# A change to a kernel

A Trainium2 kernel in raw Bass. Each change is traced through the code before it is run; then its result is given, and at the end why.

## The inputs

From the reference program:

~~~python
D_MODEL = 1024
BATCH = 1
SEQ = 256
DEPTH = 1
CTX_LEN = 256
GRID_W = 64
A_HEADS = 4
A_DK = 128
A_DV = 128
A_KW = A_HEADS * A_DK
A_VW = A_HEADS * A_DV
A_CHUNK = 64
B_WIDTH = 512
HYENA_ORDER = 2
HYENA_SHORT = 3
HYENA_EMB = 33
HYENA_BANDS = (HYENA_EMB - 1) // 2
HYENA_FFN = 64
HYENA_FAST_DECAY = 0.3
HYENA_SLOW_DECAY = 1.5
HYENA_TARGET = 1e-2
HYENA_SHIFT = 0.05
HYENA_L1_EPS = 1e-6
D_FF = 2816
N_MOD = 9
RMS_EPS = 1e-6
COL_V = 0
COL_FFW = COL_V + A_VW
COL_FBW = COL_FFW + A_KW
COL_Q = COL_FBW + A_KW
COL_G = COL_Q + A_KW
COL_HY = COL_G + A_VW
COL_MERGE = COL_HY + 3 * B_WIDTH
IN_COLS = COL_MERGE + 2 * D_MODEL
DEPTH_2 = 2
Q_BLOCK = 128
RET_CHUNK = 128
NORM_EPS = 1e-6
DIFF_HEADS = 4
DIFF_HEAD_DIM = 64
DIFF_V_DIM = 2 * DIFF_HEAD_DIM
DIFF_WIDTH = DIFF_HEADS * DIFF_V_DIM
PARTIAL_ROT_DIM = DIFF_HEAD_DIM // 4
PARTIAL_ROPE_THETA = 500000.0
RET_HEADS = 4
RET_KEY_DIM = 128
RET_VAL_DIM = 128
RET_WIDTH = RET_HEADS * RET_VAL_DIM
RET_ROPE_THETA = 10000.0
def setup_inputs(seed=0):
    out = dict(first_inputs(seed))
    for name, value in second_inputs(seed + 1).items():
        if name != "x":
            out[name + "_2"] = value
    return out
def setup_inputs(seed=0):
    import zlib
    import numpy as np
    out = dict(_drawn_inputs(seed))
    spreads = {}
    factors = {'ctx': 7.348,
     'c_ctx': 5.254,
     'hgrn_lb_logits': 8.0,
     'hyena_conv_b': 5.967,
     'hyena_freq1': 4.463,
     'hyena_freq2': 6.006,
     'diff_q_norm_2': 8.0,
     'diff_k_norm_2': 8.0,
     'diff_lam_q2_2': 8.0,
     'diff_subln_2': 5.293,
     'ret_group_norm_2': 7.334,
     'gqa_q_norm_2': 8.0,
     'gqa_k_norm_2': 8.0}
    for name, (base, spread) in spreads.items():
        noise = np.random.default_rng([zlib.crc32(name.encode()), seed]).standard_normal(out[name].shape)
        drawn = base * np.exp(spread * noise) if base else spread * noise
        out[name] = __import__('jax').numpy.asarray(drawn.astype(out[name].dtype))
    for name, factor in factors.items():
        out[name] = (out[name] * factor).astype(out[name].dtype)
    return out
~~~

## The kernel

This version passes the check below. Parts that the changes do not touch are left out, as marked.

~~~python
import math
from contextlib import ExitStack
import numpy as np
import concourse.bass as bass
from concourse import mybir
F32 = mybir.dt.float32
F32R = mybir.dt.float32r
U8 = mybir.dt.uint8
ALU = mybir.AluOpType
ACT = mybir.ActivationFunctionType
AX = mybir.AxisListType.X
ds = bass.ds
P = 128
T = 256
TT = T // P
D = 1024
KD = D // P
DFF, MLP = 2816, 4096
KFF, KMLP = DFF // P, MLP // P
HEADS = 4
LAYERS = 2
PANEL = 2048
COLS = PANEL // KD
ROWK = PANEL // D
SLOTS = 4
UNROLL = 4
LEVELS = (64, 32, 16, 8, 4, 2, 1)
# ... lines 28 to 35 left out
N_UP, N_DOWN, N_BR, N_OUT = DFF // P, DFF // (P * ROWK), 512 // (P * ROWK), D // (P * ROWK)
G_MOD = 0
G_UP1 = G_MOD + N_MOD
G_DOWN1 = G_UP1 + N_UP
G_WIN = G_DOWN1 + N_DOWN
G_PA = G_WIN + N_WIN
G_PB = G_PA + N_BR
G_OUT1 = G_PB + N_BR
G_UP2 = G_OUT1 + N_OUT
G_DOWN2 = G_UP2 + N_UP
G_LAYER = G_DOWN2 + N_DOWN
N_PROJ, N_MIN, N_MOUT = 30, MLP // COLS, MLP // (P * ROWK)
O_BR = N_PROJ
O_OUT = O_BR + 3 * N_BR
O_MIN = O_OUT + N_OUT
O_MOUT = O_MIN + N_MIN
# ... lines 52 to 54 left out
R_DOWN1 = 0
R_PA = R_DOWN1 + N_DOWN
R_PB = R_PA + N_BR
R_OUT1 = R_PB + N_BR
R_DOWN2 = R_OUT1 + N_OUT
R_LAYER = R_DOWN2 + N_DOWN
RO_BR = 0
RO_OUT = RO_BR + 3 * N_BR
RO_MOUT = RO_OUT + N_OUT
R_PER_LAYER = RO_MOUT + N_MOUT
assert PER_LAYER % UNROLL == 0 and R_PER_LAYER % 2 == 0
def columns(*sizes):
    out, at = {}, 0
# ... lines 68 to 81 left out
def shape_constants():
    f4 = np.float32
# ... lines 84 to 99 left out
    pos = np.arange(T, dtype=f4)
# ... lines 101 to 125 left out
    for n, h in enumerate(LEVELS):
        same = (p[:, None] // (2 * h)) == (p[None] // (2 * h))
        first = (p // h) % 2 == 0
        masks[:, n] = same & first[:, None] & ~first[None]
        masks[:, len(LEVELS) + n] = same & ~first[:, None] & first[None]
    masks[:, -1] = np.eye(P)
    quarter = D // 4
    omega = (1.0 / (f4(10000.0) ** (np.arange(quarter, dtype=f4) / f4(quarter)))).astype(f4)
    rows = T // 64
    ar = np.arange(rows, dtype=f4)[:, None] * omega
# ... lines 136 to 144 stand in the diff
        w = 2 * np.pi * ((t[:, None] * f[None]) % n) / n
        im = -np.sin(w)
        im[:, 0] = np.cos(np.pi * t)
        return np.concatenate([np.cos(w), im], 1)
# ... lines 149 to 164 left out
    z = np.concatenate([tt[:, None], np.cos(ang), -np.sin(ang)], -1).astype(f4)
    zT = np.zeros((P, T), f4)
    zT[:33] = z.T
    def flat(x):
        return np.ascontiguousarray(np.asarray(x, f4).reshape(P, -1))
    return {
# ... lines 171 to 177 stand in the diff
    }
def build(nc, stream, xT, ctxT, vec1, vec2, lbrow, hyw, mats, tabs, masks, posemb, hyc, window, zT, spectra, out):
    with ExitStack() as ctx:
# ... lines 181 to 185 left out
        whi, wlo = (sb(n, [P, 2, PANEL], F32R) for n in ("whi", "wlo"))
        xhi, xlo = (sb(n, [P, KD, 2 * T], F32R) for n in ("xhi", "xlo"))
        ahi, alo = (x[:, 0:2 * ROWK].rearrange("p (r k) t -> p r k t", k=ROWK) for x in (xhi, xlo))
        h = sb("h", [P, KD, T])
        big = sb("big", [P, 50, T])
        bigf = big[:].rearrange("p c t -> p (c t)")
# ... lines 192 to 197 left out
        ones = sb("ones", [P, P])
# ... lines 199 to 203 left out
        ws = sb("ws", [P, 10880])
        ps = ctx.enter_context(nc.psum_tensor("ps", [P, 8, 512], F32))
        def W(at, *shape):
            n = int(np.prod(shape))
            v = ws[:, at:at + n]
            if len(shape) == 2:
                v = v.rearrange("p (a b) -> p a b", b=shape[1])
            if len(shape) == 3:
                v = v.rearrange("p (a b c) -> p a b c", b=shape[1], c=shape[2])
            if len(shape) == 4:
                v = v.rearrange("p (a b c d) -> p a b c d", b=shape[1], c=shape[2], d=shape[3])
            return v
# ... lines 216 to 224 left out
            return v2[:, a:a + n]
        def mt(name):
            a = MATS[name][0]
# ... lines 228 to 234 stand in the diff
        Vc = W(1024, TT, 512)
        sc = [W(2048, TT, 512), W(3072, TT, 512)]
        lrow = W(4096, 2, 1024)
        lgc = W(6144, TT, 512)
        XC = [W(1024, HEADS * TT, P + 1), W(2056, HEADS * TT, P + 1)]
        S = W(3088, TT, HEADS, T)
# ... lines 241 to 265 left out
        DQ, DK, GQ, GK, RQ, RK, RG, GT = 0, 4, 8, 12, 14, 18, 22, 26
# ... lines 267 to 287 left out
        def hid_src(t):
            if t == T:
                return lambda i: big[:, ds(i * ROWK, ROWK), :]
            return lambda i: big[:, ds(i * (2 * ROWK), 2 * ROWK), :].rearrange("p (k b) t -> p k (b t)", b=2)
        def chunk_src(c0):
            return lambda i: big[:, ds(i * ROWK + c0, ROWK), :]
# ... lines 294 to 303 left out
        N_FIRST = 8
# ... lines 305 to 312 left out
        per = {}
        def lsem(name, n=0):
            s = sem(name)
            per[name] = n
            return s
# ... lines 318 to 321 left out
        panel_used = sem("panel_used")
        act_hi = sem("act_hi")
# ... lines 324 to 327 left out
        x_in = sem("x_in")
# ... lines 329 to 334 left out
        v2_in = lsem("v2_in", 1)
# ... lines 336 to 338 left out
        dve_link = lsem("dve_link", DVE_LINKS)
        act_link = lsem("act_link", ACT_LINKS)
        c_silu, c_split, c_zero = sem("c_silu"), sem("c_split"), sem("c_zero")
        mod_copied, mod_turned, mod_added = sem("mod_copied"), sem("mod_turned"), sem("mod_added")
        cols_set = sem("cols_set")
        h_set = sem("h_set")
# ... lines 345 to 350 stand in the diff
        lb_diff, lb_sig, lb_set = sem("lb_diff"), sem("lb_sig"), sem("lb_set")
        cf_done, cln_done, ck_done, csum_done, cdec_done, ckey_done, cst_done, cst_out = (
# ... lines 353 to 363 left out
        gate_done = lsem("gate_done", 6)
        gate1_done = sem("gate1_done")
        gate1_on = sem("gate1_on")
        gate_on = lsem("gate_on", 4)
        proj_out = lsem("proj_out", N_PROJ)
        lam_mul, lam_mm, lam_exp, lam_set = (lsem("lam_" + n, 1) for n in ("mul", "mm", "exp", "set"))
        rp_sq, rp_sum, rp_rs = (lsem("rp_" + n, 4) for n in ("sq", "sum", "rs"))
        rp_n, rp_rot, rp_done = lsem("rp_n", 4), lsem("rp_rot", 6), lsem("rp_done", 6)
        sc_mm, sc_max, sc_exp, sc_w, sc_turn, sc_wT = (lsem("sc_" + n, 16) for n in ("mm", "max", "exp", "w", "turn", "wT"))
        pv_mm, pv_out = lsem("pv_mm", 8), lsem("pv_out", 8)
        rt_arg, rt_dec, rt_mm, rt_mul, rt_pv, rt_out = (lsem("rt_" + n, 4) for n in ("arg", "dec", "mm", "mul", "pv", "out"))
        sub_sq, sub_sum, sub_rs, sub_done = (lsem("sub_" + n, 1) for n in ("sq", "sum", "rs", "done"))
        gn_mean, gn_cen, gn_sq, gn_sum, gn_rs, gn_done = (
# ... lines 377 to 382 stand in the diff
            phase = first[1] if isinstance(first, tuple) else first
            g0 = first[0] if isinstance(first, tuple) else first
            if count >= 2 * UNROLL:
                with eng.Fori(0, count // UNROLL) as i:
                    for j in range(UNROLL):
                        body(i * UNROLL + j, g0 + (i * UNROLL + j), (phase + j) % UNROLL)
            else:
                for j in range(count - count % UNROLL):
                    body(j, g0 + j, (phase + j) % UNROLL)
            for j in range(count - count % UNROLL, count):
                body(j, g0 + j, (phase + j) % UNROLL)
        def layer_panel(l, off):
            return (l * PER_LAYER + (G_LAYER + off), G_LAYER + off)
        block = ctx.enter_context(nc.Block())
        @block.sync
        def _(sp):
# ... lines 399 to 409 left out
            sp.wait_ge(layer_done, 4 * (1 + LAYERS))
# ... lines 411 to 413 left out
        def _(pool):
            pool.wait_ge(const_set, 3)
            def high(g, s, turn, n=PANEL):
                pool.wait_ge(landed[s], (turn + 1) * 16)
                if not isinstance(g, int) or g >= 2:
                    pool.wait_ge(panel_used, g - 1)
# ... lines 420 to 433 left out
        def _(dve):
# ... lines 435 to 445 left out
            def low(g, s, halved=False):
# ... lines 447 to 449 left out
                if not isinstance(g, int) or g >= 2:
                    dve.wait_ge(panel_used, g - 1)
# ... lines 452 to 455 left out
            def part_low(src, r, r_phase, t):
                dve.wait_ge(act_hi, r + 1)
                v.tensor_tensor(alo[:, r_phase % 2, :, 0:t], src, ahi[:, r_phase % 2, :, 0:t].bitcast(F32),
                                ALU.subtract).then_inc(act_lo, 1)
            def row_stage(first, n, src, r0, r_phase, t, last=True, begun=False):
                if not begun:
                    part_low(src(0), r0, r_phase, t)
                g0, phase = first if isinstance(first, tuple) else (first, first)
                def body(i, g, s):
                    low(g + 1, (s + 1) % SLOTS)
                    part_low(src(i + 1), r0 + (i + 1), r_phase + (s - phase) % UNROLL + 1, t)
                panel_loop(dve, first, n - 1, body)
                if last:
                    low(g0 + n, (phase + n) % SLOTS)
                return g0 + n
            def norm_step(k, n, src, gain, shift, dst0, l=None):
                val = (lambda c: at(norm_hi, l, c, base=5 * KD)) if l is not None else (lambda c: c)
                tmp = bigf[:, 4096:4096 + KD * T].rearrange("p (k t) -> p k t", t=T)
                if k == 0:
                    dve.wait_ge(rstd_done, n + 1 if l is None else at(rstd_done, l, n + 1, base=6))
# ... lines 476 to 490 left out
            def residual(out0, end, add):
                for b in range(4):
                    if b < 3:
                        dve.wait_ge(sums_out, out0 + (b + 1))
                    else:
                        dve.wait_ge(panel_used, end)
                    add(b)
            v.memset(ones[:], 1.0).then_inc(const_set, 1)
# ... lines 499 to 506 left out
            def gcol(n):
                return lambda k: gains[:, n, k:k + 1]
            def mcolumn(n, who):
                return lambda k: mcol[:, 8 * n + k, who:who + 1]
# ... lines 511 to 547 left out
            def mod_group(i, beside=lambda j: None):
# ... lines 549 to 553 left out
                v.tensor_tensor(mcol[:, ds(i * 8, 8), :], ps[:, 4, 0:16].rearrange("p (c b) -> p c b", b=2),
                                m1("mod_b", 0, 72)[:, ds(i * 8, 8)].unsqueeze(2).to_broadcast([P, 8, 2]), ALU.add
                                ).then_inc(mod_added, 1)
            low(0, 0, True)
            for i in range(3):
# ... lines 559 to 566 stand in the diff
            mod_group(3)
            dve.wait_ge(cols_set, 2)
            for n, src, g0 in ((0, h, 4), (1, hc, 6)):
                for half in range(2):
                    def beside(j):
                        norm_step(4 * half + j, n, src, gcol(n), mcolumn(0, n), n * T)
                        if half and j == 3:
                            norm_step(KD, n, src, gcol(n), mcolumn(0, n), n * T)
# ... lines 575 to 579 left out
            for n, (m, who) in enumerate(((2, 0), (2, 1), (8, 0))):
                v.tensor_scalar(gains[:, 5 + n], mod(m, who), 0.5, None, ALU.mult).then_inc(cols_set, 1)
            dve.wait_ge(cols_set, 8)
# ... lines 583 to 588 stand in the diff
                    v.tensor_tensor(hid, hid, ps[:, bank, 0:t], ALU.mult).then_inc(hid_done, 1)
# ... lines 590 to 596 stand in the diff
                    last = v.scalar_tensor_tensor(hc[:, k], ps[:, k, T:2 * T], gains[:, 6, k:k + 1], hc[:, k], ALU.mult,
                                                  ALU.add)
                last.then_inc(h_set, 1)
            residual(0, G_DOWN1 + N_DOWN, down1)
            norm(2, h, gcol(2), mcolumn(3, 0), 0)
            norm(3, hc, gcol(3), mcolumn(3, 1), T)
# ... lines 603 to 720 left out
            def convolve(c0, c1):
                for c in range(c0, c1):
                    src = big[:, HY + c]
# ... lines 724 to 767 left out
            dve.wait_ge(panel_used, G_PA + N_BR)
# ... lines 769 to 774 left out
            def gated(b):
                one, two = flatc(MG + 2 * b, 2), flatc(MG + 8 + 2 * b, 2)
                step(v.tensor_tensor(two, two, ps[:, 4 + b], ALU.mult))
                v.tensor_tensor(one, one, two, ALU.add).then_inc(gate1_done, 1)
                if b == 1:
# ... lines 780 to 798 stand in the diff
                if k % 2:
                    last.then_inc(layer_done, 1)
            with dve.Fori(0, LAYERS) as l:
                link[0], link[1] = l, 0
                first = layer_panel(l, 0)
                low(first[0], first[1] % SLOTS)
# ... lines 805 to 884 left out
                rl = l * R_PER_LAYER + R_LAYER
# ... lines 886 to 920 left out
                dve.wait_ge(panel_used, branch_end(0))
# ... lines 922 to 930 left out
                dve.wait_ge(panel_used, branch_end(1))
# ... lines 932 to 939 left out
                def gated_last(b):
# ... lines 941 to 943 left out
                    if b == 1:
                        part_low(chunk_src(GT)(0), rl + RO_OUT, R_LAYER + RO_OUT, T)
                residual(at(sums_out, l, 0, base=12), branch_end(2), gated_last)
                end = row_stage(layer_panel(l, O_OUT), N_OUT, chunk_src(GT), rl + RO_OUT, R_LAYER + RO_OUT, T, begun=True)
                def add_res_done(b):
                    two = h[:, 2 * b:2 * b + 2].rearrange("p c t -> p (c t)")
                    v.tensor_tensor(two, two, ps[:, 4 + b], ALU.add).then_inc(res_done, 1)
# ... lines 951 to 961 stand in the diff
        def _(act):
            a = nc.scalar
# ... lines 964 to 978 left out
            def squares(n, src, b):
                sq = bigf[:, (n % 2) * 2048:(n % 2) * 2048 + 2048].rearrange("p (k t) -> p k t", t=T)
                a.activation(sq[:, 2 * b:2 * b + 2], src[:, 2 * b:2 * b + 2], ACT.Square).then_inc(sq_done, 1)
            def norm_rms(n, bank, l=None):
                act.wait_ge(sum_done, n + 1 if l is None else at(sum_done, l, n + 1, base=6))
                rms(rstd[:, n % 2], ps[:, bank, 0:T], D, 0, step if l is None else lstep).then_inc(rstd_done, 1)
            def norm_high(k, n, shift, dst0, l=None):
                tmp = bigf[:, 4096:4096 + KD * T].rearrange("p (k t) -> p k t", t=T)
                c = n * KD + k + 1
                act.wait_ge(norm_scaled, at(norm_scaled, l, c, base=5 * KD) if l is not None else c)
                bias = {} if shift is None else {"bias": shift(k)}
                a.activation(xhi[:, k, dst0:dst0 + T], tmp[:, k], ACT.Identity, **bias).then_inc(norm_hi, 1)
            def norm_parts(n, shift, dst0, l=None):
                for k in range(KD):
# ... lines 993 to 1019 stand in the diff
            a.activation(scol[:, 0:2 * KD], m1("c", 0, 2 * KD), ACT.Silu).then_inc(c_silu, 1)
            act.wait_ge(c_silu, 1)
            act.wait_ge(c_zero, 1)
            a.activation(cst[:, 0:4 * KD].rearrange("p (k b) -> p k b", b=4)[:, :, 0:2],
                         scol[:, 0:2 * KD].rearrange("p (k b) -> p k b", b=2), ACT.Identity).then_inc(c_silu, 1)
# ... lines 1025 to 1039 left out
            def high(g, s, turn):
                act.wait_ge(landed[s], (turn + 1) * 16)
                if not isinstance(g, int) or g >= 2:
                    act.wait_ge(panel_used, g - 1)
                a.activation(whi[:, s % 2, PANEL // 2:], landing[:, s, PANEL // 2:], ACT.Identity).then_inc(hi_act, 1)
            def mod_group(i, beside=lambda j: None):
                for j in range(UNROLL):
                    act.wait_ge(panel_used, i * UNROLL + (G_MOD + j + 1))
                    a.activation(mrow[0:4, j], ps[0:4, j % 2, 0:COLS], ACT.Identity).then_inc(mod_copied, 1)
# ... lines 1049 to 1056 left out
            act.wait_ge(x_in, 48)
            act.wait_ge(const_set, 3)
            for b in range(4):
                act.wait_ge(h_set, b + 1)
# ... lines 1061 to 1068 left out
            for n, g0 in ((0, 4), (1, 6)):
                for half in range(2):
                    mod_group(g0 + half, lambda j: norm_high(4 * half + j, n, mcolumn(0, n), n * T))
            mod_group(8)
            spill(1)
            act.wait_ge(mod_turned, N_MOD)
            act.dma_start(ws[:, 4096:6144], lbrow).then_inc(lb_in, 16)
            act.dma_start(mask_in, masks).then_inc(mask_landed, 16)
# ... lines 1077 to 1084 stand in the diff
                squares(2, h, b)
                squares(3, hc, b)
            norm_rms(2, 0)
            norm_rms(3, 1)
            norm_parts(2, mcolumn(3, 0), 0)
            norm_parts(3, mcolumn(3, 1), T)
            def win(i):
                act.wait_ge(panel_used, G_WIN + i + 1)
                two = ps[:, i % 4 if i < N_FIRST else 4 + i % 2].rearrange("p (u n) -> p u n", n=COLS)
# ... lines 1094 to 1097 left out
                elif i < 6:
                    d, half = divmod(i - 2, 2)
# ... lines 1100 to 1111 left out
            for d in range(2):
# ... lines 1113 to 1121 left out
                a.activation(s0[d], ps[:, 2 + d].rearrange("p (g e) -> p g e", e=P), ACT.Identity).then_inc(cst_out, 1)
# ... lines 1123 to 1127 left out
            for m, (d, n) in enumerate(levels[:-1]):
                act.wait_ge(lv_diff, m + 1)
                if n < len(LEVELS):
                    first, second = halves(EMf[m % 2], LEVELS[n])
                    a.activation(second, second, ACT.Exp)
                    a.activation(first, first, ACT.Exp, scale=-1.0).then_inc(lv_exp, 1)
# ... lines 1134 to 1153 left out
            for o in range(2):
                act.wait_ge(turn_done, o + 1)
                a.activation(uT, ps[:, 0:2], ACT.Identity).then_inc(uT_done, 1)
# ... lines 1157 to 1162 left out
            row_stage(G_PB, N_BR, chunk_src(ZC[0]), R_PB, T)
            row_stage(G_OUT1, N_OUT, chunk_src(MG), R_OUT1, T, lambda i: act.wait_ge(gate1_done, 1 + i + 1))
            log_exp()
            for b in range(4):
                act.wait_ge(h_set, 8 + b + 1)
                squares(4, h, b)
# ... lines 1169 to 1176 stand in the diff
                squares(5, h, b)
            norm_rms(5, 7)
            with act.Fori(0, LAYERS) as l:
                link[0], link[1] = l, 0
                log_exp()
                for b in range(4):
# ... lines 1183 to 1189 stand in the diff
                act.wait_ge(lam_mm, at(lam_mm, l, 1))
                a.activation(scol[:, 38:40], ps[:, 5, 0:2], ACT.Exp).then_inc(lam_exp, 1)
                act.wait_ge(tab_in, 16)
                dests = ((VD, 0), (VD, 1), (VR, 0), (VR, 1), (VG, 0))
                def projected(i):
                    act.wait_ge(panel_used, l * PER_LAYER + (G_LAYER + i + 1))
                    two = ps[:, i % 2].rearrange("p (u n) -> p u n", n=COLS)
# ... lines 1197 to 1246 left out
                def retained(f):
                    act.wait_ge(rt_pv, at(rt_pv, l, f + 1))
                    a.activation(big[:, RQ + f], ps[:, 1, 0:T], ACT.Identity).then_inc(rt_out, 1)
# ... lines 1250 to 1269 left out
                def branch_high(n, i):
                    g, j = O_BR + n * N_BR + i, R_LAYER + RO_BR + n * N_BR + i
                    act.wait_ge(panel_used, layer_panel(l, g)[0] - 1)
                    a.activation(ahi[:, j % 2, :, 0:T], chunk_src(BRANCHES[n][0])(i), ACT.Identity).then_inc(act_hi, 1)
# ... lines 1274 to 1300 left out
                mfirst = layer_panel(l, O_MIN)
                def relu2(i, g, s):
                    j = (s - mfirst[1]) % UNROLL
                    act.wait_ge(panel_used, g + 1)
                    a.activation(rtmp[j % 2], ps[:, j], ACT.Relu).then_inc(relu_done, 1)
# ... lines 1306 to 1314 stand in the diff
            mm = nc.tensor.matmul
            def product(out, w_hi, w_lo, x_hi, x_lo, first, last):
                mm(out, w_hi, x_hi, start=first, stop=False, skip_group_check=True)
                mm(out, w_hi, x_lo, start=False, stop=False, skip_group_check=True)
                return mm(out, w_lo, x_hi, start=False, stop=last, skip_group_check=True)
            def feature_panel(s, outs, x0, t):
# ... lines 1321 to 1326 left out
            def token_panel(s, outs, x0, n):
                for u, out in enumerate(outs):
                    for k in range(KD):
                        x = slice(x0 + u * P, x0 + (u + 1) * P)
# ... lines 1331 to 1337 stand in the diff
                        ins = product(out, whi[:, s % 2, w], wlo[:, s % 2, w], ahi[:, r % 2, k, 0:t], alo[:, r % 2, k, 0:t],
# ... lines 1339 to 1344 stand in the diff
                    pe.wait_ge(norm_lo, base + (k + 1))
                    for c, (out, opens) in enumerate(outs):
                        w = slice(k * COLS, (k + 1) * COLS) if token else slice(k * COLS + c * P, k * COLS + (c + 1) * P)
                        x = slice(x0 + c * P, x0 + (c + 1) * P) if token else slice(x0, x0 + t)
                        a = whi[:, s % 2, w], wlo[:, s % 2, w]
# ... lines 1350 to 1380 stand in the diff
                    pe.wait_ge(lo_done, g + 1)
# ... lines 1382 to 1388 stand in the diff
                    last.then_inc(panel_used, 1)
                for i in range(UNROLL):
                    one(i, g0 + i, (g0 + i) % UNROLL, False)
                panel_loop(pe, g0 + UNROLL, N_UP - UNROLL, lambda i, g, s: one(i + UNROLL, g, s, True))
# ... lines 1393 to 1405 left out
            def filter_step(q):
                if q == F_MLP:
                    pe.wait_ge(hy_in, 64)
                    mm(ps[0:64, 5, 0:T], hw1, zfeat[0:33], start=True, stop=True).then_inc(fl_mm, 1)
                if q == F_MLP + 2:
                    pe.wait_ge(fl_sin, 1)
                    mm(ps[0:64, 5, 0:T], hw2, h2[0:64], start=True, stop=True).then_inc(fl_mm, 1)
# ... lines 1413 to 1441 left out
            def mod_group(i):
                for j in range(UNROLL):
# ... lines 1444 to 1449 left out
                    last.then_inc(panel_used, 1)
                    if j:
                        turn(i, j - 1)
                    filter_step(i * UNROLL + j)
                turn(i, UNROLL - 1)
# ... lines 1455 to 1476 stand in the diff
                if i >= 4:
                    pe.wait_ge(win_out, i - 3 if i < N_FIRST else i - 1)
                bank = i % 4 if i < N_FIRST else 4 + i % 2
                if i >= 6:
                    last = feature_panel(s, halves_of(bank), 0, T)
                else:
# ... lines 1483 to 1485 left out
                    if i == 0:
                        streamed(s, opened([ps[:, bank, 0:COLS], ps[:, bank, COLS:2 * COLS]]), 0, COLS, 2 * KD, token=True)
                        streamed(s, opened(both), T, COLS, 3 * KD, token=True).then_inc(panel_used, 1)
# ... lines 1489 to 1494 left out
                last.then_inc(panel_used, 1)
# ... lines 1496 to 1498 left out
            for d, order in enumerate(("after", "before")):
# ... lines 1500 to 1506 left out
                mm(ps[:, near], ones[:], lgc[:, far], start=False, stop=True).then_inc(csum_done, 1)
# ... lines 1508 to 1553 left out
            for o in range(2):
# ... lines 1555 to 1568 left out
                for m in range(4):
                    if m % 2 == 0:
                        pe.wait_ge(pf_done, 2 * o + m // 2 + 1)
                    for c in range(4):
                        f = (Pf, Pi)[m // 2][:, m % 2, c * P:(c + 1) * P]
                        last = mm(halves_of(6 + c // 2)[c % 2], f, idft[:, m], start=m == 0 and c % 2 == 0, stop=m == 3,
                                  skip_group_check=True)
# ... lines 1576 to 1588 stand in the diff
                    pe.wait_ge(lo_done, l * PER_LAYER + (G_LAYER + i + 1))
                    if i >= 2:
                        pe.wait_ge(proj_out, at(proj_out, l, i - 1))
# ... lines 1592 to 1599 left out
                    last.then_inc(panel_used, 1)
# ... lines 1601 to 1694 left out
                rl = l * R_PER_LAYER + R_LAYER
# ... lines 1696 to 1698 left out
                def retention_squares():
                    pe.wait_ge(gn_sq, at(gn_sq, l, 1))
                    for x in range(4):
                        last = mm(halves_of(4 + x // 2)[x % 2], ones[:], nsq[:, x], start=True, stop=True)
                    last.then_inc(gn_sum, 1)
                branch_stage(0, between=retention_squares)
# ... lines 1705 to 1712 stand in the diff
                    if not isinstance(i, int) or i >= 4:
                        pe.wait_ge(relu_done, at(relu_done, l, 0) + (i - 3))
# ... lines 1715 to 1727 stand in the diff
    return w.reshape(KD, P, n, COLS).transpose(2, 1, 0, 3).reshape(n, P, PANEL)
def _row_panels(w):
    n = w.shape[0] // (P * ROWK)
    return w.reshape(n, ROWK, P, D).transpose(0, 2, 1, 3).reshape(n, P, PANEL)
# ... lines 1732 to 1741 left out
def kernel(**inputs):
# ... lines 1743 to 1746 left out
    def first(name):
# ... lines 1748 to 1752 left out
    at = np.cumsum([0, 512, 512, 512, 512, 512, 512, 512, 512, 128, 128, 3072])
# ... lines 1754 to 1796 left out
~~~

## The check

Each version is built for the chip and then run in the instruction-level simulator with its race detector on. The run must end, and the outputs must be finite and agree with the reference within bounds. A version can fail by a data race, a semaphore race, a deadlock, NaN or inf, wrong values, a read of memory that it has not written, or a refusal by the build. The simulator fills memory that was never written with NaN and refuses most reads of bytes that still belong to an earlier tile. The race detector takes semaphore waits and drains, with what follows from them, as order. Queue order serves between TensorE's matmuls and transposes, except in the row-tile case below; on another engine it does not order a compute instruction's write after an earlier compute instruction's read, whatever the distance. It also counts as data races, when nothing orders them, two engines on one PSUM bank and 32-partition quadrant, reads included; two matmuls from different row tiles of one tiling mode into one bank and quadrant; and two Pool instructions in which different Q7 cores both read or both write the same 16 partitions, the cores being counted from each operand's start partition. A wait on an engine's compute instruction covers its earlier compute instructions. Most reads of SBUF or PSUM bytes last written under another tensor's name are refused, padding included.

## Change 1, to the kernel above

~~~diff
--- before.py
+++ after.py
@@ -136,9 +136,9 @@
     ac = np.arange(64, dtype=f4)[:, None] * omega
     er = np.concatenate([np.sin(ar), np.cos(ar)], -1)
     ec = np.concatenate([np.sin(ac), np.cos(ac)], -1)
-    emb = np.concatenate([np.broadcast_to(er[:, None], (rows, 64, D // 2)),
-                          np.broadcast_to(ec[None], (rows, 64, D // 2))], -1).reshape(T, D).astype(f4)
-    posemb = emb.T.reshape(KD, P, T).transpose(1, 0, 2)
+    half = KD // 2
+    posemb = np.concatenate([er.T.reshape(half, P, rows).transpose(1, 0, 2).reshape(P, -1),
+                             ec.T.reshape(half, P, 64).transpose(1, 0, 2).reshape(P, -1)], 1).astype(f4)
     n = 2 * T
     f = np.arange(T)
     def dft(t):
@@ -171,7 +171,7 @@
         "mats": np.concatenate([mats[k] for k in MATS], 1),
         "tabs": np.concatenate([tabs[k] for k in TABS], 1),
         "masks": np.ascontiguousarray(masks.reshape(P, -1)),
-        "posemb": flat(posemb),
+        "posemb": np.ascontiguousarray(posemb),
         "hyc": np.concatenate([flat(hyc[k]) for k in HYC], 1),
         "window": flat(window),
         "zT": zT,
@@ -228,7 +228,9 @@
             return mat[:, a:a + P]
         ident = mt("ident")
         hc = W(0, KD, T)
-        pos = W(2048, KD, T)
+        POS = (KD // 2) * (T // 64 + 64)
+        pos_row = W(2048, KD // 2, T // 64)
+        pos_col = W(2048 + (KD // 2) * (T // 64), KD // 2, 64)
         mrow = W(4096, UNROLL, COLS)
         mask_in = W(6144, (2 * len(LEVELS) + 1) * P)
         Vx = W(0, TT, 512)
@@ -345,6 +347,7 @@
         sums_out = lsem("sums_out", 9)
         sq_done, sum_done, rstd_done = lsem("sq_done", 8), lsem("sum_done", 2), lsem("rstd_done", 2)
         norm_scaled, norm_hi, norm_lo = lsem("norm_scaled", 16), lsem("norm_hi", 16), lsem("norm_lo", 16)
+        x_free = lsem("x_free", 1)
         silu_done, hid_done = sem("silu_done"), sem("hid_done")
         res_done = lsem("res_done", 4)
         win_out = sem("win_out")
@@ -377,6 +380,8 @@
             lsem("gn_" + n, 1) for n in ("mean", "cen", "sq", "sum", "rs", "done"))
         relu_done, m_done = lsem("relu_done", N_MIN), lsem("m_done", N_MIN)
         layer_done = lsem("layer_done", 4)
+        def following(s, l, c, base=0):
+            return at(s, l, c + per[s.name], base)
         def at(s, l, c, base=0):
             return l * per[s.name] + (base + c)
         def panel_loop(eng, first, count, body):
@@ -559,8 +564,11 @@
                 mod_group(i)
             dve.wait_ge(x_in, 48)
             for b in range(4):
-                v.tensor_tensor(h[:, 2 * b:2 * b + 2], h[:, 2 * b:2 * b + 2], pos[:, 2 * b:2 * b + 2], ALU.add
-                                ).then_inc(h_set, 1)
+                for k in (2 * b, 2 * b + 1):
+                    grid = h[:, k].rearrange("p (r c) -> p r c", c=64)
+                    add = pos_row[:, k].unsqueeze(2) if k < KD // 2 else pos_col[:, k - KD // 2].unsqueeze(1)
+                    last = v.tensor_tensor(grid, grid, add.to_broadcast([P, T // 64, 64]), ALU.add)
+                last.then_inc(h_set, 1)
             dve.wait_ge(mod_added, 1 + 2)
             for n, (m, who) in enumerate(((1, 0), (1, 1))):
                 v.tensor_scalar(gains[:, n], mod(m, who), 1.0, None, ALU.add).then_inc(cols_set, 1)
@@ -583,6 +591,9 @@
             def up_stage(g0, which, t, last=True):
                 def body(i, g, s):
                     low(g + 1, (s + 1) % SLOTS)
+                    if isinstance(i, int) and i == N_UP - 1:
+                        r0 = (R_DOWN1, R_DOWN2)[which]
+                        part_low(hid_src(t)(0), r0, r0, t)
                     dve.wait_ge(silu_done, which * KFF + i + 1)
                     hid = hid_chunk(i, t)
                     bank = 2 * ((s - g0) % UNROLL) + 1
@@ -590,7 +601,7 @@
                 panel_loop(dve, g0, N_UP, body)
             up_stage(G_UP1, 0, 2 * T)
             dve.wait_ge(hid_done, KFF)
-            row_stage(G_DOWN1, N_DOWN, hid_src(2 * T), R_DOWN1, R_DOWN1, 2 * T)
+            row_stage(G_DOWN1, N_DOWN, hid_src(2 * T), R_DOWN1, R_DOWN1, 2 * T, begun=True)
             def down1(b):
                 for k in (2 * b, 2 * b + 1):
                     v.scalar_tensor_tensor(h[:, k], ps[:, k, 0:T], gains[:, 5, k:k + 1], h[:, k], ALU.mult, ALU.add)
@@ -780,19 +791,19 @@
                     part_low(chunk_src(MG)(0), R_OUT1, R_OUT1, T)
             residual(3, G_PB + N_BR, gated)
             row_stage(G_OUT1, N_OUT, chunk_src(MG), R_OUT1, R_OUT1, T, begun=True)
-            def scaled_add(col):
+            def scaled_add(col, b0):
                 def add(b):
                     for k in (2 * b, 2 * b + 1):
-                        last = v.scalar_tensor_tensor(h[:, k], ps[:, k // 2, (k % 2) * T:(k % 2 + 1) * T], col(k), h[:, k],
+                        last = v.scalar_tensor_tensor(h[:, k], ps[:, b0 + b, (k % 2) * T:(k % 2 + 1) * T], col(k), h[:, k],
                                                       ALU.mult, ALU.add)
                     last.then_inc(h_set, 1)
                 return add
-            residual(6, G_OUT1 + N_OUT, scaled_add(mcolumn(5, 0)))
+            residual(6, G_OUT1 + N_OUT, scaled_add(mcolumn(5, 0), 0))
             norm(4, h, gcol(4), mcolumn(6, 0), 0)
             up_stage(G_UP2, 1, T)
             dve.wait_ge(hid_done, 2 * KFF)
-            row_stage(G_DOWN2, N_DOWN, hid_src(T), R_DOWN2, R_DOWN2, T, last=False)
-            residual(9, G_DOWN2 + N_DOWN, scaled_add(gcol(7)))
+            row_stage(G_DOWN2, N_DOWN, hid_src(T), R_DOWN2, R_DOWN2, T, last=False, begun=True)
+            residual(9, G_DOWN2 + N_DOWN, scaled_add(gcol(7), 4))
             dve.wait_ge(rstd_done, 6)
             for k in range(KD):
                 last = v.scalar_tensor_tensor(h[:, k], h[:, k], m1("final", k), rstd[:, 1], ALU.mult, ALU.mult)
@@ -951,11 +962,12 @@
                 residual(at(sums_out, l, 3, base=12), end, add_res_done)
                 norm(1, h, lambda k: m2("mlp_norm", k), None, 0, l)
                 low_stage(layer_panel(l, O_MIN), N_MIN)
-                dve.wait_ge(m_done, at(m_done, l, N_MIN))
-                end = row_stage(layer_panel(l, O_MOUT), N_MOUT, chunk_src(0), rl + RO_MOUT, R_LAYER + RO_MOUT, T, last=False)
+                part_low(chunk_src(0)(0), rl + RO_MOUT, R_LAYER + RO_MOUT, T)
+                end = row_stage(layer_panel(l, O_MOUT), N_MOUT, chunk_src(0), rl + RO_MOUT, R_LAYER + RO_MOUT, T, last=False,
+                                begun=True)
                 def add_layer_done(b):
                     two = h[:, 2 * b:2 * b + 2].rearrange("p c t -> p (c t)")
-                    v.tensor_tensor(two, two, ps[:, b], ALU.add).then_inc(layer_done, 1)
+                    v.tensor_tensor(two, two, ps[:, 4 + b], ALU.add).then_inc(layer_done, 1)
                 residual(at(sums_out, l, 6, base=12), end, add_layer_done)
             assert link[1] == per["dve_link"], link[1]
         @block.scalar
@@ -993,27 +1005,37 @@
                     norm_high(k, n, shift, dst0, l)
             def mcolumn(n, who):
                 return lambda k: mcol[:, 8 * n + k, who:who + 1]
+            def first_high(src, r_phase, t, free):
+                act.wait_ge(x_free, free)
+                a.activation(ahi[:, r_phase % 2, :, 0:t], src(0), ACT.Identity).then_inc(act_hi, 1)
             def up_stage(g0, which, t):
                 def body(i, g, s):
+                    if isinstance(i, int) and i == N_UP - 1:
+                        act.wait_ge(hid_done, which * KFF + ROWK)
+                        first_high(hid_src(t), (R_DOWN1, R_DOWN2)[which], t, which + 1)
                     act.wait_ge(panel_used, g + 1)
                     a.activation(hid_chunk(i, t), ps[:, 2 * ((s - g0) % UNROLL), 0:t], ACT.Silu).then_inc(silu_done, 1)
                 panel_loop(act, g0, N_UP, body)
-            def row_stage(first, n, src, r_phase, t, ready=None):
-                phase = first[1] if isinstance(first, tuple) else first
+            def row_stage(first, n, src, r_phase, t, ready=None, begun=False):
+                g0, phase = first if isinstance(first, tuple) else (first, first)
+                skip = 1 if begun else 0
                 def body(i, g, s):
                     if ready is not None:
-                        ready(i)
+                        ready(i + skip)
                     act.wait_ge(panel_used, g - 1)
-                    r = (r_phase + (s - phase) % UNROLL) % 2
-                    a.activation(ahi[:, r, :, 0:t], src(i), ACT.Identity).then_inc(act_hi, 1)
-                panel_loop(act, first, n, body)
+                    j = (r_phase + (s - phase) % UNROLL) % 2
+                    a.activation(ahi[:, j, :, 0:t], src(i + skip), ACT.Identity).then_inc(act_hi, 1)
+                rest = (g0 + skip, phase + skip) if isinstance(first, tuple) else first + skip
+                panel_loop(act, rest, n - skip, body)
+            def hid_ready(which):
+                return lambda i: act.wait_ge(hid_done, i * ROWK + (which * KFF + ROWK))
             act.dma_start(mat[:], mats).then_inc(small_in, 16)
             act.dma_start(hyin[0:64], hyw).then_inc(hy_in, 16)
             act.dma_start(zfeat, zT).then_inc(hy_in, 16)
             act.dma_start(hwindow.rearrange("p u c -> p (u c)"), window).then_inc(hy_in, 16)
             act.dma_start(ws[:, FILT:FILT + 2048], hyc[:, 0:2048]).then_inc(hy_in, 16)
             act.dma_start(h[:].rearrange("p k t -> p (k t)"), xT).then_inc(x_in, 16)
-            act.dma_start(ws[:, 2048:4096], posemb).then_inc(x_in, 16)
+            act.dma_start(ws[:, 2048:2048 + POS], posemb).then_inc(x_in, 16)
             act.dma_start(ws[:, 0:2048], ctxT).then_inc(x_in, 16)
             act.dma_start(v2all[:], vec2.rearrange("l p n -> p l n")).then_inc(small_in, 16)
             act.wait_ge(vec_in, 16)
@@ -1077,8 +1099,7 @@
             act.dma_start(dft.rearrange("p u f -> p (u f)"), hyc[:, 0:1024]).then_inc(dft_in, 16)
             act.wait_ge(kf_out, 32)
             up_stage(G_UP1, 0, 2 * T)
-            act.wait_ge(hid_done, KFF)
-            row_stage(G_DOWN1, N_DOWN, hid_src(2 * T), R_DOWN1, 2 * T)
+            row_stage(G_DOWN1, N_DOWN, hid_src(2 * T), R_DOWN1, 2 * T, hid_ready(0), begun=True)
             log_exp()
             for b in range(4):
                 act.wait_ge(h_set, 4 + b + 1)
@@ -1169,8 +1190,7 @@
             norm_rms(4, 6)
             norm_parts(4, mcolumn(6, 0), 0)
             up_stage(G_UP2, 1, T)
-            act.wait_ge(hid_done, 2 * KFF)
-            row_stage(G_DOWN2, N_DOWN, hid_src(T), R_DOWN2, T)
+            row_stage(G_DOWN2, N_DOWN, hid_src(T), R_DOWN2, T, hid_ready(1), begun=True)
             log_exp()
             for b in range(4):
                 act.wait_ge(h_set, 12 + b + 1)
@@ -1183,7 +1203,7 @@
                     act.wait_ge(layer_done, at(layer_done, l, b + 1))
                     squares(0, h, b)
                 a.activation(v2[:].unsqueeze(1), v2all[:, ds(l, 1), :], ACT.Identity).then_inc(v2_in, 1)
-                norm_rms(0, 6, l)
+                norm_rms(0, 1, l)
                 norm_parts(0, None, 0, l)
                 act.wait_ge(v2_in, at(v2_in, l, 1))
                 a.activation(scol[:, 48:56], m2("decay", 0, 8), ACT.Exp)
@@ -1306,9 +1326,17 @@
                     act.wait_ge(relu_done, at(relu_done, l, 1) + i)
                     a.activation(big[:, ds(i * 2, 2), :].rearrange("p c t -> p (c t)"), rtmp[j % 2], ACT.Square
                                  ).then_inc(m_done, 1)
-                panel_loop(act, mfirst, N_MIN, relu2)
-                act.wait_ge(m_done, at(m_done, l, N_MIN))
-                row_stage(layer_panel(l, O_MOUT), N_MOUT, chunk_src(0), R_LAYER + RO_MOUT, T)
+                panel_loop(act, mfirst, N_MIN - UNROLL, relu2)
+                for i in range(N_MIN - UNROLL, N_MIN):
+                    if i == N_MIN - 1:
+                        act.wait_ge(m_done, at(m_done, l, 1))
+                        first_high(chunk_src(0), R_LAYER + RO_MOUT, T, at(x_free, l, 1, base=2))
+                    relu2(i, layer_panel(l, O_MIN + i)[0], (mfirst[1] + i) % UNROLL)
+                row_stage(layer_panel(l, O_MOUT), N_MOUT, chunk_src(0), R_LAYER + RO_MOUT, T,
+                          lambda i: act.wait_ge(m_done, at(m_done, l, 1) + i), begun=True)
+                for b in range(4):
+                    act.wait_ge(layer_done, following(layer_done, l, b + 1))
+                    squares(0, h, b)
             assert link[1] == per["act_link"], link[1]
         @block.tensor
         def _(pe):
@@ -1331,7 +1359,7 @@
                         c = slice(k * COLS, k * COLS + n)
                         last = product(out, xhi[:, k, x], xlo[:, k, x], whi[:, s % 2, c], wlo[:, s % 2, c], k == 0, k == KD - 1)
                 return last
-            def row_panel(s, r, outs, t, first, last, by_banks=False):
+            def row_panel(s, r, outs, t, first, last, by_banks=False, beside=None):
                 for j, (out, opens) in enumerate(outs):
                     for k in range(ROWK):
                         w = slice(k * D + j * P, k * D + (j + 1) * P)
@@ -1339,6 +1367,8 @@
                                       first and opens and k == 0, last and k == ROWK - 1)
                     if by_banks and j % 2 and j < KD - 1:
                         ins.then_inc(sums_out, 1)
+                    if beside is not None and j in (5, 6):
+                        beside(j - 5)
                 return ins
             def streamed(s, outs, x0, t, base, token=False):
                 for k in range(KD):
@@ -1350,31 +1380,40 @@
                         b = xhi[:, k, x], xlo[:, k, x]
                         last = product(out, *(b + a if token else a + b), k == 0 and opens, k == KD - 1)
                 return last
+            def last_panel(s, outs, t):
+                for k in range(KD):
+                    for c, (out, opens) in enumerate(outs):
+                        w = slice(k * COLS + c * P, k * COLS + (c + 1) * P)
+                        last = product(out, whi[:, s % 2, w], wlo[:, s % 2, w], xhi[:, k, 0:t], xlo[:, k, 0:t],
+                                       k == 0 and opens, k == KD - 1)
+                    if k == KD // 2 - 1:
+                        last.then_inc(x_free, 1)
+                return last
             def opened(outs):
                 return [(out, c == 0) for c, out in enumerate(outs)]
             def sums(b0, t=T):
                 if t == T:
                     return [(ps[:, b0 + j // 2, (j % 2) * T:(j % 2 + 1) * T], j % 2 == 0) for j in range(KD)]
                 return [(ps[:, j, 0:t], True) for j in range(KD)]
-            def row_stage(first, n, r0, r_phase, outs, t, by_banks=False, between=lambda: None):
+            def row_stage(first, n, r0, r_phase, outs, t, by_banks=False, between=lambda: None, beside=None):
                 g0, phase = first if isinstance(first, tuple) else (first, first)
                 def one(i, g, s, begins, ends):
                     pe.wait_ge(lo_done, g + 1)
                     pe.wait_ge(act_lo, r0 + i + 1)
-                    row_panel(s, r_phase + (s - phase) % UNROLL, outs, t, begins, ends, by_banks and ends).then_inc(panel_used, 1)
+                    row_panel(s, r_phase + (s - phase) % UNROLL, outs, t, begins, ends, by_banks and ends,
+                              beside if ends else None).then_inc(panel_used, 1)
                 one(0, g0, phase % UNROLL, True, False)
                 between()
                 nxt = (g0 + 1, phase + 1) if isinstance(first, tuple) else g0 + 1
                 panel_loop(pe, nxt, n - 2, lambda i, g, s: one(i + 1, g, s, False, False))
                 one(n - 1, g0 + (n - 1), (phase + n - 1) % UNROLL, False, True)
-            def norm_sums(n, bank, l=None):
-                sq = bigf[:, (n % 2) * 2048:(n % 2) * 2048 + 2048].rearrange("p (k t) -> p k t", t=T)
-                for k in range(KD):
-                    if k % 2 == 0:
-                        c = 4 * n + k // 2 + 1
-                        pe.wait_ge(sq_done, c if l is None else at(sq_done, l, c, base=24))
-                    last = mm(ps[:, bank, 0:T], ones[:], sq[:, k], start=k == 0, stop=k == KD - 1)
-                last.then_inc(sum_done, 1)
+            def norm_sum(n, bank, b, sq):
+                pe.wait_ge(sq_done, sq)
+                for k in (2 * b, 2 * b + 1):
+                    x = bigf[:, (n % 2) * 2048 + k * T:(n % 2) * 2048 + (k + 1) * T]
+                    last = mm(ps[:, bank, 0:T], ones[:], x, start=k == 0, stop=k == KD - 1, skip_group_check=True)
+                if b == 3:
+                    last.then_inc(sum_done, 1)
             def up_stage(g0, which, t, base=None):
                 def one(i, g, s, reused):
                     j = (s - g0) % UNROLL
@@ -1382,7 +1421,9 @@
                     if reused:
                         pe.wait_ge(hid_done, i + (which * KFF - UNROLL + 1))
                     outs = [ps[:, 2 * j, 0:t], ps[:, 2 * j + 1, 0:t]]
-                    if isinstance(i, int) and i == 0 and base is not None:
+                    if isinstance(i, int) and i == N_UP - 1:
+                        last = last_panel(s, [(o, True) for o in outs], t)
+                    elif isinstance(i, int) and i == 0 and base is not None:
                         last = streamed(s, [(o, True) for o in outs], 0, t, base)
                     else:
                         last = feature_panel(s, outs, 0, t)
@@ -1455,22 +1496,20 @@
             for i in range(4):
                 mod_group(i)
             pe.wait_ge(const_set, 3)
-            norm_sums(0, 2)
-            norm_sums(1, 3)
+            for n in range(2):
+                for b in range(4):
+                    norm_sum(n, 2 + n, b, 4 * n + b + 1)
             for i in range(4, N_MOD // UNROLL):
                 mod_group(i)
             pe.wait_ge(norm_lo, 2 * KD)
             up_stage(G_UP1, 0, 2 * T)
             pe.wait_ge(hid_done, KFF)
-            row_stage(G_DOWN1, N_DOWN, R_DOWN1, R_DOWN1, sums(0, 2 * T), 2 * T, by_banks=True)
-            for k in range(KD):
-                if k % 2 == 0:
-                    pe.wait_ge(sq_done, 8 + k + 2)
+            def both_sums(b):
                 for n in range(2):
-                    sq = bigf[:, n * 2048 + k * T:n * 2048 + (k + 1) * T]
-                    last = mm(ps[:, n, 0:T], ones[:], sq, start=k == 0, stop=k == KD - 1)
-                    if k == KD - 1:
-                        last.then_inc(sum_done, 1)
+                    norm_sum(n, n, b, 8 + 2 * b + 2)
+            row_stage(G_DOWN1, N_DOWN, R_DOWN1, R_DOWN1, sums(0, 2 * T), 2 * T, by_banks=True, beside=both_sums)
+            both_sums(2)
+            both_sums(3)
             def win(i):
                 g, s = G_WIN + i, (G_WIN + i) % UNROLL
                 pe.wait_ge(lo_done, g + 1)
@@ -1576,13 +1615,19 @@
                 last.then_inc(y_mm, 1)
             row_stage(G_PA, N_BR, R_PA, R_PA, sums(0), T)
             row_stage(G_PB, N_BR, R_PB, R_PB, sums(4), T, by_banks=True)
-            row_stage(G_OUT1, N_OUT, R_OUT1, R_OUT1, sums(0), T, by_banks=True)
-            norm_sums(4, 6)
+            row_stage(G_OUT1, N_OUT, R_OUT1, R_OUT1, sums(0), T, by_banks=True,
+                      beside=lambda b: norm_sum(4, 6, b, 16 + b + 1))
+            for b in (2, 3):
+                norm_sum(4, 6, b, 16 + b + 1)
             up_stage(G_UP2, 1, T, base=4 * KD)
-            row_stage(G_DOWN2, N_DOWN, R_DOWN2, R_DOWN2, sums(0), T, by_banks=True)
-            norm_sums(5, 7)
+            pe.wait_ge(hid_done, KFF + 20)
+            row_stage(G_DOWN2, N_DOWN, R_DOWN2, R_DOWN2, sums(4), T, by_banks=True,
+                      beside=lambda b: norm_sum(5, 0, b, 20 + b + 1))
+            for b in (2, 3):
+                norm_sum(5, 0, b, 20 + b + 1)
+            for b in range(4):
+                norm_sum(0, 1, b, 24 + b + 1)
             with pe.Fori(0, LAYERS) as l:
-                norm_sums(0, 6, l)
                 pe.wait_ge(lam_mul, at(lam_mul, l, 1))
                 mm(ps[:, 5, 0:2], ones[:], scol[:, 32:34], start=True, stop=True).then_inc(lam_mm, 1)
                 def proj(i):
@@ -1705,8 +1750,10 @@
                 pe.wait_ge(gn_rs, at(gn_rs, l, 1))
                 branch_stage(1)
                 branch_stage(2, by_banks=True)
-                row_stage(layer_panel(l, O_OUT), N_OUT, rl + RO_OUT, R_LAYER + RO_OUT, sums(4), T, by_banks=True)
-                norm_sums(1, 0, l)
+                row_stage(layer_panel(l, O_OUT), N_OUT, rl + RO_OUT, R_LAYER + RO_OUT, sums(4), T, by_banks=True,
+                          beside=lambda b: norm_sum(1, 0, b, at(sq_done, l, 4 + b + 1, base=24)))
+                for b in (2, 3):
+                    norm_sum(1, 0, b, at(sq_done, l, 4 + b + 1, base=24))
                 mfirst = layer_panel(l, O_MIN)
                 def up(i, g, s):
                     pe.wait_ge(lo_done, g + 1)
@@ -1715,13 +1762,20 @@
                     outs = halves_of((s - mfirst[1]) % 4)
                     if isinstance(i, int) and i == 0:
                         last = streamed(s, opened(outs), 0, T, at(norm_lo, l, KD, base=5 * KD))
+                    elif isinstance(i, int) and i == N_MIN - 1:
+                        last = last_panel(s, opened(outs), T)
                     else:
                         last = feature_panel(s, outs, 0, T)
                     last.then_inc(panel_used, 1)
                 for i in range(4):
                     up(i, mfirst[0] + i, (mfirst[1] + i) % UNROLL)
-                panel_loop(pe, layer_panel(l, O_MIN + 4), N_MIN - 4, lambda i, g, s: up(i + 4, g, s))
-                row_stage(layer_panel(l, O_MOUT), N_MOUT, rl + RO_MOUT, R_LAYER + RO_MOUT, sums(0), T, by_banks=True)
+                panel_loop(pe, layer_panel(l, O_MIN + 4), N_MIN - 8, lambda i, g, s: up(i + 4, g, s))
+                for i in range(N_MIN - 4, N_MIN):
+                    up(i, mfirst[0] + i, (mfirst[1] + i) % UNROLL)
+                row_stage(layer_panel(l, O_MOUT), N_MOUT, rl + RO_MOUT, R_LAYER + RO_MOUT, sums(4), T, by_banks=True,
+                          beside=lambda b: norm_sum(0, 1, b, following(sq_done, l, b + 1, base=24)))
+                for b in (2, 3):
+                    norm_sum(0, 1, b, following(sq_done, l, b + 1, base=24))
 def _column_panels(w, cols):
     w = w[:, cols] if cols is not None else w
     n = w.shape[1] // COLS
~~~

### Trace

1. Hunks in order.
 - Position table split into row and column parts; `pos_row`, `pos_col` in `ws`; `POS` = 4*(4+64) = 272 columns.
 - New semaphore `x_free` (per layer 1) and helper `following`.
 - DVE adds positions per chunk k.
 - DVE `up_stage` runs the first `part_low` of the down stage inside its last body; both down stages get `begun=True`.
 - `scaled_add` takes a bank; DOWN2 moves from banks 0-3 to 4-7.
 - MOUT: `m_done` wait removed on DVE, banks become 4-7.
 - ACT: `first_high`, `begun` and `hid_ready` in `row_stage`; a smaller posemb DMA.
 - ACT `norm_rms(0, 6, l)` becomes `norm_rms(0, 1, l)`; the relu2 tail is unrolled; four `squares(0, h, b)` are added at the end of each layer.
 - PE: `last_panel`, `beside`, `norm_sum` replacing `norm_sums`; sums moved into the last row panel, banks changed.

2. Positions. `er.T` reshaped to [4,128,4] and transposed puts row data in 16 columns; `ec` follows in 256 columns. `pos_row` starts at 2048 and `pos_col` at 2064, so all 272 columns are written by the DMA before `x_in` reaches 48. For k<4 the add is [P,4,1] broadcast over 64; for k>=4 it is [P,1,64] broadcast over 4. The h view is [P,4,64]. Token r*64+c gets er[r] and ec[c], as before. This closes.

3. Does the early write of `ahi` overtake the last up panel? `ahi` is `xhi[:,0:4]`. `last_panel` runs k outermost and raises `x_free` on the last matmul of k=3. The Trainium skill's TensorE page says matmuls start and complete in program order, so chunks 0-3 are no longer read. ACT waits `x_free` 1 (UP1), 2 (UP2), then `at(x_free, l, 1, base=2)` = l+3, matching one increment per stage. DVE writes `alo` only after `act_hi`, which follows. Closed.

4. Is there a cycle? N_UP = 22, so the loop takes 20 trips and i=20, 21 are Python ints. At i=21 DVE first runs `low(g+1)` and then waits `act_hi`. ACT waits `hid_done` 2, long met, and `x_free`. PE's panel 21 waits `lo_done` g+1, raised by the previous DVE body, and `hid_done` 18, also met. Nothing waits on panel 21's completion before `x_free`. No cycle.

5. Row stage after `begun`. N_DOWN = 11; ACT loops over 10 with `first + skip`; at i=0 the slot is (r_phase+1)%2, source `src(1)`, wait `panel_used` >= g0, so the whole up stage is done. `hid_ready` at index 1 waits for 4 hidden chunks, at index 10 for 22. For MOUT, `m_done` at index 15 asks for l*16+16. These agree with the producers.

6. `beside` in the last row panel. `sums_out` is raised at j=1, 3, 5; `beside(0)` comes after j=5 and `beside(1)` after j=6. `beside(0)` needs squares of b=0, which need the residual of b=0, which needs the increment at j=1. `beside(1)` needs the one at j=3. The b=3 residual waits `panel_used`, raised at j=7 after both. No cycle. In DOWN1 `both_sums(0)` writes banks 0 and 1, which hold j=0, 1; `sq_done` 10 follows `h_set` 5, which follows the DVE reads of both. Closed.

7. DOWN2 banks. Up panel 20 uses banks 0, 1 and panel 21 banks 2, 3. PE waits `hid_done` KFF+20, so chunks 18 and 19 in banks 4-7 have been read. `sums(4)` opens there while ACT and DVE may still read banks 0-3. Residual 9 uses `scaled_add(gcol(7), 4)`, reading banks 4-7. These agree.

8. Where does norm 5 put its sum and where is it read? PE now runs `norm_sum(5, 0, b, 20 + b + 1)` for all b, so the sum of squares lands in `ps[:, 0, 0:T]`. On ACT the lines between the hunk that ends with `act.wait_ge(h_set, 12 + b + 1)` and the hunk that starts inside the layer loop are printed and unaltered: `squares(5, h, b)`, then `norm_rms(5, 7)`. The six lines there count the same before (1177-1182) and after (1197-1202). So ACT reads `ps[:, 7, 0:T]`.

9. What does bank 7 hold? `sums(4)` maps j=6 to bank 7, columns 0:T. It is therefore the DOWN2 product for output chunk 6: 128 x 256 signed MLP outputs, not a sum of squares. No later instruction writes bank 7 before the read: `norm_sum(0, 1, ...)` writes bank 1. The DVE residual read of bank 7 precedes `h_set` 16 and so the read by ACT; hence no PSUM collision, only wrong operands.

10. What follows? `rms` itself is left out, but `log_exp()` precedes it, and its inputs are a value, the divisor D and an output `rstd`. A reciprocal root of a negative mean, by Ln and Exp or otherwise, has no finite value; only positive sums are meaningful there. About half of bank 7 should be negative, far beyond 1e-6. `rstd[:, 1]` then holds NaN, and DVE multiplies `h[:, k]` by it under `m1("final", k)` after `rstd_done` 6. All of h is affected on those tokens and partitions, before layer 0.

11. The layer loop. ACT's loop start still prints `act.wait_ge(layer_done, at(layer_done, l, b + 1))` and `squares(0, h, b)`, as context lines. The end of the body adds four more. Layer 0 raises `sq_done` 25-28, 29-32 and 33-36; layer 1's start raises 37-40, although `lsem("sq_done", 8)` allows 8 per layer.

12. Is that harmful? At the start of layer 1 ACT rewrites `bigf` 0:2048. The end squares of b=3 imply that PE passed `beside(0)` and `beside(1)`, since layer_done's last increment waits on `panel_used`. The reads for b=2 and b=3 come after the row panel and are waited on by nothing before ACT's second write, because `norm_rms(0, 1, l)` with its `sum_done` wait comes later. PE reading while ACT writes is a data race. Further, layer 1's norm 1 waits 37-40 and is satisfied early by the duplicates.

13. MOUT banks: relu panels use banks 0-3, `sums(4)` uses 4-7, and `add_layer_done` reads `ps[:, 4 + b]`. `norm_sum(0, 1, ...)` and `norm_rms(0, 1, l)` agree on bank 1. `norm_sum(1, 0, ...)` keeps the former bank 0. These close.

14. Weighing. Two faults stand. The stale bank in `norm_rms(5, 7)` is certain on every schedule and is met before the layer loop. The repeated squares give a race only at the change from layer 0 to layer 1. The first is expected to show as NaN from the root or logarithm of negative sums; the race is the second candidate, and plain wrong values would need `rms` to tolerate negatives. The forecast is NaN first.

Verdict before the run: it produces NaN or inf (chance of passing: 3 in 100).

### Result

The version produced NaN or inf.

~~~text
NonfiniteError: dt.float32@ps_set+3584:[[4096, 128], [1, 256]]_acted has 16416 nan elements, 50.09765625%
~~~

## Trying a fix

Steps 8 to 10 found this fault: `ps_set+3584` with `[1, 256]` is bank 7, columns 0:T, read by `norm_rms(5, 7)`, and 16416 NaN of 32768 are its negative half. Steps 11 and 12 name the second slip, the repeated `squares(0, h, b)`, mended too.

~~~diff
--- before.py
+++ after.py
@@ -1196,11 +1196,11 @@
                 act.wait_ge(h_set, 12 + b + 1)
                 squares(5, h, b)
-            norm_rms(5, 7)
+            norm_rms(5, 0)
+            for b in range(4):
+                act.wait_ge(layer_done, b + 1)
+                squares(0, h, b)
             with act.Fori(0, LAYERS) as l:
                 link[0], link[1] = l, 0
                 log_exp()
-                for b in range(4):
-                    act.wait_ge(layer_done, at(layer_done, l, b + 1))
-                    squares(0, h, b)
                 a.activation(v2[:].unsqueeze(1), v2all[:, ds(l, 1), :], ACT.Identity).then_inc(v2_in, 1)
                 norm_rms(0, 1, l)
~~~

`norm_rms(5, 0)` reads the bank that `norm_sum(5, 0, ...)` fills. With the first squares ahead of the loop, `sq_done` runs 25-28 before it, 29-32 for norm 1 and 33-36 at the end of layer 0, as PE's waits expect, 8 per layer. Bank 1 is free before `norm_sum(0, 1, ...)`. The remaining risk is a race in the left-out lines that the NaN hid; the printed counts agree, so a pass is likely. Chance of passing: 85 in 100.

The patched version passed the check.

The run confirms that the message is gone and that the check passes with both mends; it was not run on a chip. The patch cures the bank fault by naming the bank that holds the sum. Moving the first squares ahead of the loop adds no wait and keeps the change's overlap. No run tested that hunk alone, so the race it is meant to remove is not proven. That the NaN share is the negative half rests on the left-out `rms`.

## Why change 1 failed

A reader of PSUM has to name the bank that its producer filled; the printed lines of the two engines decide this. Before the change `norm_sums(5, 7)` and `norm_rms(5, 7)` agreed. For the second fault, a counting semaphore identifies a producer only while each trip raises it as often as its consumers' targets assume.

A chip would be harmed too: by the code, the same wrong bank would be read there, giving a false `rstd` for the final norm (not run).

The trace in hindsight. The forecast was right. Steps 8 and 9 decided it.

Step 14 is false in "only at the change from layer 0 to layer 1": layer 1's norm 1 waits 37-40, met by the duplicate squares, so its sums can race inside layer 1. The end sums wait 41-44, met by the norm 1 squares. Step 12 had already noted the first. Step 4's "20 trips" is a miscount: `Fori(0, count // UNROLL)` makes five trips of four panels, and on TensorE four trips after four unrolled panels; i=20 and 21 are Python ints all the same. Step 7 says too much in that banks 0-3 may still be read when `sums(4)` opens: the first row panel also waits `act_lo`, which follows both engines' reads of panel 20's banks 0 and 1, so only panel 21's banks 2 and 3 may still be read. Its conclusion holds.

The patched version lacks this second fault: it raises 25-28 before the loop, then 29-32, 33-36, 37-40 and 41-44. The race itself was never shown by a run, since the NaN was reported first.

Step 10 rested on the left-out `rms`; the result supports its reading that negatives are not tolerated.

To carry over. When a change moves an accumulation to another PSUM bank, check every reader of the old bank, including context lines the diff leaves alone. When a producer is moved across a loop's edge, check that its old copy is gone and recount the semaphore per trip.
